# A change to a kernel

A Trainium2 kernel in raw Bass. Each change is traced through the code before it is run; then its result is given, and at the end why.

## The inputs

From the reference program:

~~~python
D_MODEL = 1024
BATCH = 1
SEQ = 512
DEPTH = 2
DEC_BATCH = 8
DEC_SEQ = 8
PAST_LEN = 2048
PAGE_SIZE = 128
N_MIXERS = 2
N_MLA_LAYERS = (DEPTH + N_MIXERS - 1) // N_MIXERS
N_SSM_LAYERS = DEPTH // N_MIXERS
N_HEADS = 16
D_NOPE = 64
D_ROPE = 32
D_V = 64
Q_LORA = 512
KV_LORA = 256
ROPE_THETA = 10000.0
Q_BLOCK = 128
D_IN_MLA = Q_LORA + KV_LORA + D_ROPE
GROUP_SIZE = 16
N_GROUPS = D_MODEL // GROUP_SIZE
STATE_DIM = 64
DT_MIN = 1e-3
DT_MAX = 1e-1
D_FF = 4 * D_MODEL
EPS = 1e-6
kernel_name = "hybrid_mla_s5_decoder_step"
~~~

The reference program's inputs, by name, type and shape:

~~~text
x_prompt: float32 [1, 512, 1024]
x_sample: float32 [8, 8, 1024]
cache_ckv: float32 [1, 160, 128, 256]
cache_kpe: float32 [1, 160, 128, 32]
state_ssm_re: float32 [1, 8, 64, 64]
state_ssm_im: float32 [1, 8, 64, 64]
page_table: int32 [8, 16]
norm_mix: float32 [2, 1024]
norm_mlp: float32 [2, 1024]
norm_final: float32 [1024]
mla_w_in: float32 [1, 1024, 800]
mla_q_norm: float32 [1, 512]
mla_kv_norm: float32 [1, 256]
mla_w_q_up: float32 [1, 512, 1536]
mla_w_kv_up: float32 [1, 256, 2048]
mla_w_o: float32 [1, 1024, 1024]
ssm_a_re: float32 [1, 64, 64]
ssm_a_im: float32 [1, 64, 64]
ssm_log_dt: float32 [1, 64]
ssm_b_re: float32 [1, 64, 64, 16]
ssm_b_im: float32 [1, 64, 64, 16]
ssm_c_re: float32 [1, 64, 16, 64]
ssm_c_im: float32 [1, 64, 16, 64]
ssm_d: float32 [1, 1024]
ssm_w_glu: float32 [1, 1024, 2048]
mlp_w1: float32 [2, 1024, 4096]
mlp_w2: float32 [2, 4096, 1024]
~~~

## The kernel

This version passes the check below. Parts that the changes do not touch are left out, as marked.

~~~python
from contextlib import ExitStack
import math
import concourse.bass as bass
from concourse import mybir
from concourse.alu_op_type import AluOpType as ALU
F32 = mybir.dt.float32
F32R = mybir.dt.float32r
BF16 = mybir.dt.bfloat16
I32 = mybir.dt.int32
ACT = mybir.ActivationFunctionType
AX = mybir.AxisListType
ds = bass.ds
P = 128
D = 1024
KT = D // P
SEQ, DEC_B, DEC_Q = 512, 8, 8
NS = DEC_B * DEC_Q
N = SEQ + NS
HALF = N // 2
HEADS, NOPE, ROPE, DV = 16, 64, 32, 64
QL_D, KV_D = 512, 256
HD = NOPE + ROPE
SCALE = HD ** -0.5
PAIRS = HEADS // 2
BLK = SEQ // P
PAGES, PAGE = 16, 128
# ... lines 27 to 33 left out
NC = N // T
PC = SEQ // T
SEG = 32
# ... lines 37 to 44 left out
HI, LO = 0, 1
# ... lines 46 to 49 left out
CREDIT = 1
class Tally:
    def __init__(self, sem):
        self.sem, self.n, self.i, self.stride, self.k = sem, 0, None, 0, 0
    def add(self, k=1):
# ... lines 55 to 62 left out
    def enter(self, i, stride):
        self.i, self.stride, self.k = i, stride, 0
    def leave(self, count):
        assert self.k == self.stride, (self.k, self.stride)
        self.n += count * self.stride
        self.i = None
def build(nc, I, O):
    ctx = ExitStack()
    with ctx:
        def sb(name, shape, dt=F32):
            return ctx.enter_context(nc.sbuf_tensor(name, shape, dt))
        def sem(name):
            return ctx.enter_context(nc.semaphore(name))
# ... lines 76 to 80 left out
        side, hR = sb_with_parts("side", [P, 2 * KT * N], [P, KT, 2, N], F32R)
# ... lines 82 to 88 left out
        ropeq = sb("ropeq", [P, N])
        ropek = sb("ropek", [P, N])
# ... lines 91 to 95 left out
        sq = sb("sq", [P, 2, N])
        kpR = sb("kpR", [P, N])
        acc = sb("acc", [P, N])
        rstd = sb("rstd", [P, N])
        tmpa = sb("tmpa", [P, 2, N])
# ... lines 101 to 105 left out
        def view(n):
            offset[0] += n
            assert offset[0] <= 18432, offset[0]
            return arena[:, offset[0] - n:offset[0]]
# ... lines 110 to 114 left out
        ckvT = view(2 * N).rearrange("p (r n) -> p r n", r=2)
        QL = view(2 * 1024).rearrange("p (r n) -> p r n", r=2)
        QPE = view(1024)
        OLT = view(2 * 1024).rearrange("p (r b n) -> p r b n", r=2, b=DEC_B)
        flat_c = view(2048)
        cq_tail = flat_z[:, offset[0] - HALF:offset[0]]
        CN = flat_c.rearrange("p (b n) -> p b n", b=DEC_B)
# ... lines 122 to 136 stand in the diff
        probT = view(2 * SEQ).rearrange("p (a t n) -> p a t n", a=2, t=BLK)
        offset[0] = mark - 1024
        SW = PAST + DEC_Q
        KP3 = cut_view(PAGES * 3 * ROPE).rearrange("p (g z n) -> p g z n", g=PAGES, z=3)
# ... lines 141 to 145 left out
        S = view(2 * SW).rearrange("p (a n) -> p a n", a=2)
# ... lines 147 to 154 left out
        KP0 = wraw[:, 1, :, :].rearrange("p k n -> p (k n)").rearrange("p (g n) -> p g n", n=ROPE)
# ... lines 156 to 181 left out
        view = in_arena
        U = flat_h.rearrange("p (g c) -> p g c", g=GROUPS)
        X = view(SEGS * GP * 2 * SEG).rearrange("p (s q a j) -> p s q a j", s=SEGS, a=2, j=SEG)
# ... lines 185 to 197 left out
        bank01 = ctx.enter_context(nc.psum_tensor("bank01", [P, 2, 512], F32))
        bank23 = ctx.enter_context(nc.psum_tensor("bank23", [P, 2, 512], F32))
        bank45 = ctx.enter_context(nc.psum_tensor("bank45", [P, 2, 512], F32))
        bank67 = ctx.enter_context(nc.psum_tensor("bank67", [P, 2, 512], F32))
# ... lines 202 to 208 stand in the diff
        HDR = nc.dram_tensor("s5_input", (D, T, NC), F32, kind="Internal").ap()
        ones_set = sem("ones_set")
        waited = sem("waited")
        const_in = sem("const_in")
# ... lines 213 to 231 left out
        var_ready = sem("var_ready")
        rstd_ready = sem("rstd_ready")
        h_ready = sem("h_ready")
# ... lines 235 to 238 left out
        pstep = sem("pstep")
# ... lines 240 to 252 stand in the diff
        kp3_hi, kp3_sb, new_hi, new_sb, qh_ready = (sem("kp3_hi"), sem("kp3_sb"), sem("new_hi"), sem("new_sb"),
# ... lines 254 to 263 left out
        y_made, yt_done, yt_sb, ca_made, kd_done, kd_sb = (sem("y_made"), sem("yt_done"), sem("yt_sb"),
                                                           sem("ca_made"), sem("kd_done"), sem("kd_sb"))
# ... lines 266 to 290 left out
        H_CKV, H_MIX1 = 0, 2
# ... lines 292 to 297 left out
        def halves(t):
            return t.rearrange("p (a n) -> p a n", a=2)
# ... lines 300 to 308 left out
        w_qup = I["mla_w_q_up"][0].rearrange("(k p) n -> p k n", p=P)
# ... lines 310 to 316 left out
        def apart(eng):
            eng.sem_inc(waited, 1)
# ... lines 319 to 324 left out
        def physical(eng, i, par, g):
            at = i * (2 * PAGES) + (par * PAGES + g)
# ... lines 327 to 334 stand in the diff
            def load_block(n, src, slot=None):
                slot = n % RAW if slot is None else slot
# ... lines 337 to 344 left out
            for half in range(2):
                cols = slice(half * (D // 2), (half + 1) * (D // 2))
# ... lines 347 to 356 left out
            sp.dma_start(ropek[64:128, :], I["c_ropek"]).then_inc(const_in, 16)
            sp.dma_start(ropeq[64:128, :], I["c_ropeq"]).then_inc(const_in, 16)
# ... lines 359 to 365 stand in the diff
            sp.wait_ge(w_lo, 3)
            c0 = QL_D + KV_D
# ... lines 368 to 381 stand in the diff
                    apart(sp)
                for a in range(2):
                    sp.dma_start(CSD[:, a, ds(c * QC, QC), :],
                                 CA[:, a, :, 1:9, :].rearrange("p q k o -> p q (k o)")).then_inc(cs_out, 16)
                sp.wait_ge(yt_sb, c + 1 + CREDIT)
                if not isinstance(c, int):
                    apart(sp)
                sp.dma_start(BSTD[:, ds(c * QC, QC), :, :], bstc[:, :, :, :]).then_inc(bs_out, 16)
                sp.wait_ge(kd_sb, c + 1 + CREDIT)
                if not isinstance(c, int):
                    apart(sp)
                for r in range(T):
                    s = T - 1 - r
                    sp.dma_start(KD[GS * r:GS * r + GS, ds(c * 8, 8), :].rearrange("i g n -> g i n"),
# ... lines 396 to 404 stand in the diff
                    dst = pages[:, 0, g, :] if isinstance(g, int) else\
# ... lines 406 to 418 stand in the diff
            def load_pages(i, par):
                at = [physical(sp, i, par, g) for g in range(PAGES)]
# ... lines 421 to 499 left out
        def _(pool):
# ... lines 501 to 507 left out
            def rest_of_weights(p):
                pool.wait_ge(wq_hi, p + 1)
                if not isinstance(p, int):
                    apart(pool)
                for h in range(2):
                    for to, at, n in ((0, 0, HD), (96, 80, 16), (112, 64, 16)):
                        pool.tensor_tensor(wqL[:, :, h, to:to + n], wq_raw[h][:, :, at:at + n],
                                           wqH[:, :, h, to:to + n].bitcast(F32), ALU.subtract).then_inc(wq_lo, 1)
# ... lines 516 to 522 left out
            for j, (x, y) in enumerate(((0, 0), (1, 1), (0, 1), (1, 0))):
                pool.tensor_tensor(tw(j), f(x), Bn[:, y, :, :], ALU.mult).then_inc(pstep, 1)
            pool.wait_ge(pstep, 4)
# ... lines 526 to 536 stand in the diff
                        .unsqueeze(3).to_broadcast(shape)
                    tv = lambda j: tp[:, j, 0:QC * n * GS].rearrange("p (z a b) -> p z a b", a=n, b=GS)
                    b = [t.unsqueeze(2).to_broadcast(shape) for t in (b_re, b_im)]
# ... lines 540 to 542 left out
                pool.wait_ge(ca_made, p * 2 + CREDIT)
# ... lines 544 to 557 left out
                apart(pool)
                pool.wait_ge(cs_out, p * 32 + CREDIT)
# ... lines 560 to 573 stand in the diff
                    apart(pool)
# ... lines 575 to 635 left out
        def _(pe):
            for s in (t_done, pv_done, sc_done, dt_done, ov_done, olt_done, uk_done, yt_done, kd_done):
                pe.sem_inc(s, CREDIT)
            def transpose(out, in_, rows=None):
                k = in_.shape[0]
                b = in_.base_partition()
                return pe.transpose(out, in_, ident[b:b + k, b:b + k])
# ... lines 643 to 724 left out
            for m in range(1, 7):
# ... lines 726 to 745 left out
                if m == 6:
                    pe.wait_ge(var_ready, 1)
                    turn_powers()
                pe.wait_ge(tile_free, T_A + max(m - 2, 0))
# ... lines 750 to 765 stand in the diff
                pe.wait_ge(p_sb, p * 8 + (u + 1 + CREDIT))
                for t in range(blk + 1):
                    ins = transpose(bank23[:, u % 2, t * P:(t + 1) * P], probs[u % 3][:, t * P:(t + 1) * P])
# ... lines 769 to 774 stand in the diff
                        ins = pe.matmul(bank45[64 * h:64 * h + 64, 0, blk * P:(blk + 1) * P],
                                        V[:, t, 64 * h:64 * h + 64], probT[:, h, t, :],
                                        start=(t == 0), stop=(t == blk))
# ... lines 778 to 785 stand in the diff
            def chunk_lags(p):
                pe.wait_ge(yt_sb, p + 1 + CREDIT)
                pe.wait_ge(ca_made, p * 2 + 2 + CREDIT)
                pe.wait_ge(bbD_sb, p * 2 + 3)
                for a in range(2):
                    for q in range(QC):
                        ins = pe.matmul(bank7[2 * GS * q:2 * GS * (q + 1), 0:P],
                                        bbD[:, a, q, :],
# ... lines 794 to 867 stand in the diff
                    pe.wait_ge(page_in[par][g // 2], b * 32 + 32 * par)
                if g == 0:
                    if first:
# ... lines 871 to 883 left out
            def group_scores(b, par, g):
                n = DEC_Q if g == 8 else 256
                bank = bank45[:, g % 2, 0:n]
# ... lines 887 to 891 left out
                cols = slice(new, new + DEC_Q) if isinstance(b, int) else ds(new, DEC_Q)
                first = True
                for wp, parts in PASSES:
                    for xp in parts:
                        for r in range(2):
                            rhs = cT[g % 3][:, xp, r, :] if g < 8 else ckvN[:, xp, r, cols]
                            pe.matmul(bank, QLb[:, par, wp, r, :], rhs, start=first, stop=False)
                            first = False
# ... lines 900 to 1143 left out
        def _(act):
            for s in (sig_ready, o_sb, p_exp, sc_sb, dt_a, yt_sb):
                act.sem_inc(s, CREDIT)
            def copy(out, in_, scale=1.0):
                return act.activation(out, in_, ACT.Copy, scale=scale)
# ... lines 1149 to 1190 left out
            def cut_block(n, raw=None, place=None):
                raw = n % RAW if raw is None else raw
                place = n % CUT if place is None else place
                q = n // RAW if isinstance(n, int) else None
                act.wait_ge(w_loaded[raw], loads(n, raw))
                if not (isinstance(n, int) and n < CUT):
# ... lines 1197 to 1203 stand in the diff
                ins.then_inc(wq_hi, 1)
            def cut_tokens(dst, ready, r0):
                for k in range(KT):
                    act.wait_ge(ready, r0 + k + 1 if r0 is not None else 1)
                    act.activation(dst[:, k, HI, :], hT[:, k, :], ACT.Copy).then_inc(h_hi, 1)
# ... lines 1209 to 1219 left out
            for m in range(6):
# ... lines 1221 to 1230 left out
                if m < 2:
                    copy(halves(ckvT[:, m, :]), src).then_inc(tile_free, 1)
                else:
                    act.activation(halves(cqH[:, m - 2, :]), src, ACT.Identity,
                                   scale=vecs[:, V_Q + m - 2:V_Q + m - 1]).then_inc(cq_hi, 1)
                if m < 2:
                    c_turned(m)
# ... lines 1238 to 1244 stand in the diff
                if m == 4:
                    cut_queries_of(0)
# ... lines 1247 to 1254 left out
            def unit_exp(p, u):
                n = (UNITS[u][1] + 1) * P
                act.wait_ge(nm_ready, p * 8 + (u + 1))
                act.activation(score_banks[u % 3][:, 0:n], score_banks[u % 3][:, 0:n], ACT.Exp,
                               bias=stat[:, u % 3:u % 3 + 1],
                               accum_out=stat[:, 3 + u % 3:4 + u % 3]).then_inc(p_exp, 1)
            def unit_turned(p, u):
                blk = UNITS[u][1]
                act.wait_ge(t_done, p * 8 + (u + 1 + CREDIT))
                act.wait_ge(pv_done, p * 8 + (u // 2 * 2 + CREDIT))
                copy(probT[:, u % 2, 0:blk + 1, :].rearrange("p t n -> p (t n)"), bank23[:, u % 2, 0:(blk + 1) * P])\
                    .then_inc(pt_sb, 1)
            def heads_out(p):
                act.wait_ge(pv_done, p * 8 + 8 + CREDIT)
                copy(hT[:, ds(p, 1), 0:SEQ].rearrange("p o n -> p (o n)"), bank45[:, 0, :]).then_inc(o_sb, 2)
# ... lines 1270 to 1302 stand in the diff
                    act.wait_ge(sc_done, ring_free(b, g))
                copy(cT[g % 3][:, HI, :, :].rearrange("p r n -> p (r n)"), bank01[:, g % 2, :]).then_inc(ct_hi, 1)
                if g % 2 == 0:
                    copy(kpT3[0:3 * ROPE, g % 3, :], bank23[0:3 * ROPE, 1, 0:256]).then_inc(kt_a, 1)
            def cut_keys(b, par):
                if isinstance(b, int) and b < 2:
                    act.wait_ge(keys0_in, 16 * 2 * PAGES)
# ... lines 1310 to 1314 left out
            def cut_queries(b, par):
                cols = slice(b * P, (b + 1) * P) if isinstance(b, int) else ds(b * P, P)
# ... lines 1317 to 1348 left out
            def probs_out(b, j):
# ... lines 1350 to 1352 left out
                if j < 4:
                    copy(PT[:, 4 * j:4 * j + 4, :].rearrange("p g n -> p (g n)"), bank6[:, :]).then_inc(dt_a, 1)
# ... lines 1355 to 1360 stand in the diff
                ins = copy(kpeN3[ROPE * z:ROPE * z + ROPE, :], kpR[64:96, SEQ:N])
# ... lines 1362 to 1520 left out
        def _(dve):
# ... lines 1522 to 1524 left out
            def own(ins):
                step.add()
                return ins.then_inc(dstep, 1)
            def settle():
                dve.wait_ge(dstep, step.now())
# ... lines 1530 to 1653 left out
            dve.tensor_scalar(v0e[:, SEQ:N], bank45[:, 1, 0:NS], EPS / D, EPS * EPS, ALU.mult, ALU.add).then_inc(rows_sb, 1)
            add_square(Q_CQ, 0)
            rest_of_latent(0)
            powers(2)
# ... lines 1658 to 1664 stand in the diff
            powers(4)
# ... lines 1666 to 1686 left out
            bank = in_banks[6 % 3]
            own(tt(halves(tmpa[64:96, 0, :]), bank[64:96, :, 0:HALF], halves(ropek[64:96, :]), ALU.mult))
            tt(halves(tmpa[64:96, 1, :]), bank[96:128, :, 0:HALF], halves(ropek[96:128, :]), ALU.mult)\
                .then_inc(tile_free, 1)
            latent_rstd(1, QL_D)
# ... lines 1692 to 1701 stand in the diff
            dve.wait_ge(pw_sb, 1)
            own(dve.tensor_copy(a8[:, 0, :], PW[:, 8, :]))
            own(dve.tensor_copy(a8[:, 1, :], PW[:, 17, :]))
            settle()
# ... lines 1706 to 1760 stand in the diff
                dve.wait_ge(kp3_hi, b + 1)
                tt(KP3[:, :, 2, :], KP[:, par, :, :], KP3[:, :, 0, :].bitcast(F32), ALU.subtract).then_inc(kp3_sb, 1)
            def rest_of_queries(b, par):
                dve.wait_ge(qh_ready, b + 1)
                cols = slice(b * P, (b + 1) * P) if isinstance(b, int) else ds(b * P, P)
# ... lines 1766 to 2088 left out
    arrays, ins, outs = {}, {}, {}
# ... lines 2090 to 2092 left out
        ins[name] = nc.dram_tensor(f"in_{name}", a.shape, mybir.dt.from_np(a.dtype), kind="ExternalInput").ap()
# ... lines 2094 to 2098 left out
~~~

## The check

Each version is built for the chip and then run in the instruction-level simulator with its race detector on. The run must end, and the outputs must be finite and agree with the reference within bounds. A version can fail by a data race, a semaphore race, a deadlock, NaN or inf, wrong values, a read of memory that it has not written, or a refusal by the build. The simulator fills memory that was never written with NaN and refuses most reads of bytes that still belong to an earlier tile.

## Change 1, to the kernel above

~~~diff
--- before.py
+++ after.py
@@ -122,15 +122,17 @@
         Cp = view(2 * GP * GS).rearrange("p (a q i) -> p a q i", a=2, q=GP)
         mark = offset[0]
         cqH = cut_view(4 * N).rearrange("p (r n) -> p r n", r=4)
-        qT = view(2 * N).rearrange("p (h n) -> p h n", h=2)
-        kT = view(2 * SEQ).rearrange("p (h n) -> p h n", h=2)
+        qT = [view(2 * N).rearrange("p (h n) -> p h n", h=2), sq[:, :, :]]
+        kT = [t.rearrange("p (h n) -> p h n", h=2)
+              for t in (view(2 * SEQ), tmpa.rearrange("p a n -> p (a n)")[:, 0:2 * SEQ])]
         V = view(BLK * P).rearrange("p (t n) -> p t n", t=BLK)
         wqH = cut_view(4 * 2 * P).rearrange("p (k h n) -> p k h n", k=4, h=2)
         wqL = wR[:, 1].rearrange("p a k n -> p (a k n)")[:, 0:1024].rearrange("p (k h n) -> p k h n", k=4, h=2)
         wq_raw = [wraw[:, s].rearrange("p k n -> p (k n)")[:, N:N + 4 * HD].rearrange("p (k n) -> p k n", k=4) for s in (0, 3)]
         cq_lo = [[wrawR[:, at + HALF * a:at + HALF * a + HALF] for a in range(2)] for at in (3 * 1024, 0, 2 * 1024, 2 * 1024 + N)]
         cq_lo[3][1] = cq_tail
-        wkv = view(2 * 2 * P).rearrange("p (r c h n) -> p r c h n", r=2, c=2, h=2)
+        wkv = [t.rearrange("p (r c h n) -> p r c h n", r=2, c=2, h=2) for t in (view(2 * 2 * P), side[:, 8704:9216])]
+        swapped_part = ropek[64:96, 0:2 * NS].rearrange("p (h n) -> p h n", h=2)
         ukT = view(4 * P).rearrange("p (a n) -> p a n", a=4)
         probs_area = view(2 * SEQ)
         probs = [probs_area[:, 0:SEQ], probs_area[:, SEQ:2 * SEQ], side[:, 8192:8192 + SEQ]]
@@ -202,7 +204,7 @@
         bank6, bank7 = bank67[:, 0, :], bank67[:, 1, :]
         pair = [bank01, bank23]
         in_banks = [bank01, bank23, bank67]
-        score_banks = [bank01[:, 0, :], bank01[:, 1, :], bank6[:, :]]
+        score_banks = [bank01[:, 0, :], bank01[:, 1, :], bank45[:, 1, :]]
         BSTD = nc.dram_tensor("s5_in_to_state", (P, GP, 2, P), F32, kind="Internal").ap()
         CSD = nc.dram_tensor("s5_state_to_out", (P, 2, GP, P), F32, kind="Internal").ap()
         KD = nc.dram_tensor("s5_in_to_out", (P, GROUPS, P), F32, kind="Internal").ap()
@@ -240,13 +242,13 @@
         dprep = sem("dprep")
         kpe_raw = sem("kpe_raw")
         nat_done, nat_sb = sem("nat_done"), sem("nat_sb")
-        hw_in, wq_hi, wq_lo, cq_hi = sem("hw_in"), sem("wq_hi"), sem("wq_lo"), sem("cq_hi")
-        q_done, qn_sb, qr_sb = sem("q_done"), sem("qn_sb"), sem("qr_sb")
+        hw_in, wq_in, wq_hi, wq_lo, cq_hi = (
+            [sem("hw_in0"), sem("hw_in1")], sem("wq_in"), sem("wq_hi"), sem("wq_lo"), sem("cq_hi"))
+        q_done, qn_sb = sem("q_done"), sem("qn_sb")
         k_done, k_sb, v_done, v_sb = sem("k_done"), sem("k_sb"), sem("v_done"), sem("v_sb")
         uk_done, uk_sb, ql_done, ql_sb = sem("uk_done"), sem("uk_sb"), sem("ql_done"), sem("ql_sb")
         s_done, nm_ready, p_exp, p_sb = sem("s_done"), sem("nm_ready"), sem("p_exp"), sem("p_sb")
         t_done, pt_sb, pv_done, o_sb = sem("t_done"), sem("pt_sb"), sem("pv_done"), sem("o_sb")
-        tab_in = sem("tab_in")
         page_in = [[sem(f"page_in{a}{c}") for c in range(4)] for a in range(2)]
         page0_in, keys0_in = sem("page0_in"), sem("keys0_in")
         keys_in = [sem(f"keys_in{a}") for a in range(2)]
@@ -327,8 +329,12 @@
             return eng.value_load(ptab[0:1, at:at + 1] if isinstance(at, int) else ptab[0:1, ds(at, 1)],
                                   min_val=0, max_val=I["cache_ckv"].shape[1] - 1)
         UNITS = [(h, blk) for blk in range(BLK) for h in range(2)]
-        def before(u, ring):
-            return max(u - ring + 1, 0)
+        def ring_of_units(p, u):
+            if u >= 3:
+                return p * 8 + (u - 2) + CREDIT
+            if isinstance(p, int) and p == 0:
+                return None
+            return p * 8 + ((7, 8, 6)[u] - 8) + CREDIT
         block = ctx.enter_context(nc.Block())
         @block.sync
         def _(sp):
@@ -359,7 +365,7 @@
             sp.dma_start(cmask[:, :], I["c_cmask"]).then_inc(const_in, 16)
             sp.dma_start(nmask[:, :], I["c_nmask"]).then_inc(const_in, 16)
             sp.dma_start(ptab[:, :], I["page_table"].rearrange("a b -> (a b)").rearrange("(o n) -> o n", o=1))\
-                .then_inc(tab_in, 16)
+                .then_inc(const_in, 16)
             for m in (4, 5):
                 load_block(m, col(w_in, 0, IN_COL[m]))
             sp.wait_ge(w_hi, 3)
@@ -368,14 +374,15 @@
             sp.dma_start(wraw[:, 2, :, 64:96], w_in[:, :, c0:c0 + 32]).then_inc(w_loaded[2], 16)
             sp.dma_start(wraw[:, 2, :, 96:112], w_in[:, :, c0 + 16:c0 + 32]).then_inc(w_loaded[2], 16)
             sp.dma_start(wraw[:, 2, :, 112:128], w_in[:, :, c0:c0 + 16]).then_inc(w_loaded[2], 16)
-            def pair_weights(p):
+            def query_weights(p):
                 for h in range(2):
-                    sp.dma_start(wq_raw[h], w_qup[:, :, ds(p * (2 * HD) + h * HD, HD)]).then_inc(hw_in, 16)
+                    sp.dma_start(wq_raw[h], w_qup[:, :, ds(p * (2 * HD) + h * HD, HD)]).then_inc(wq_in, 16)
+            def pair_weights(p, par):
                 for r in range(2):
                     for c in range(2):
-                        sp.dma_start(wkv[:, r, c, :, :],
+                        sp.dma_start(wkv[par][:, r, c, :, :],
                                      w_kvup[:, r, ds(p * (2 * P), 2 * P)].rearrange("p (h c n) -> p c h n", h=2, c=2)
-                                     [:, c]).then_inc(hw_in, 16)
+                                     [:, c]).then_inc(hw_in[par], 16)
             def chunk_out(c):
                 sp.wait_ge(ca_made, c * 2 + 2 + CREDIT)
                 if not isinstance(c, int):
@@ -396,9 +403,11 @@
                                  kdc[:, P - GS * s:2 * P - GS * s]).then_inc(kd_out, 16)
             sp.wait_ge(w_hi, 5)
             sp.wait_ge(w_lo, 5)
-            pair_weights(0)
-            sp.wait_ge(tab_in, 16)
+            query_weights(0)
+            pair_weights(0, 0)
+            sp.wait_ge(const_in, 16 * 5)
             sp.wait_ge(blk_done, B_B)
+            pair_weights(1, 1)
             def first_pages(p):
                 for j in range(2):
                     g = p * 2 + j
@@ -406,13 +415,35 @@
                         pages[:, 0, ds(g, 1), :].rearrange("p o n -> p (o n)")
                     sp.dma_start(dst, I["cache_ckv"][0][ds(physical(sp, 0, 0, g), 1)].rearrange("o p n -> (o p) n"))\
                         .then_inc(page0_in, 16)
-            with sp.Fori(0, PAIRS - 1) as p:
-                sp.wait_ge(uk_done, p + 1 + CREDIT)
+                for j in range(4):
+                    g = p * 4 + j
+                    sp.dma_start(KP0[:, ds(g, 1), :].rearrange("p o n -> p (o n)"),
+                                 I["cache_kpe"][0][ds(physical(sp, 0, 0, g), 1)].rearrange("o p n -> (o p) n"))\
+                        .then_inc(keys0_in, 16)
+            def loads_of_pair(p, par):
+                sp.wait_ge(v_done, p + 1)
                 apart(sp)
-                pair_weights(p + 1)
+                pair_weights(p + 2, par)
+                chunk_out(p - 1)
+                sp.wait_ge(wq_lo, p * 6 + 12)
+                apart(sp)
+                query_weights(p + 2)
                 first_pages(p)
-                chunk_out(p)
-            first_pages(PAIRS - 1)
+            sp.wait_ge(wq_hi, 1)
+            sp.wait_ge(wq_lo, 6)
+            query_weights(1)
+            sp.wait_ge(v_done, 1)
+            pair_weights(2, 0)
+            sp.wait_ge(wq_lo, 12)
+            query_weights(2)
+            first_pages(0)
+            loads_of_pair(1, 1)
+            with sp.Fori(0, PAIRS // 2 - 2) as i:
+                loads_of_pair(i * 2 + 2, 0)
+                loads_of_pair(i * 2 + 3, 1)
+            for p in (PAIRS - 2, PAIRS - 1):
+                chunk_out(p - 1)
+                first_pages(p)
             sp.wait_ge(q_done, 2 * PAIRS)
             for m in (0, 1, 3):
                 load_block(B_B + m, col(w_o, 0, m))
@@ -526,11 +557,11 @@
             pool.tensor_tensor(bb[:, 0], tw(0), tw(1), ALU.subtract).then_inc(bb_made, 1)
             pool.tensor_tensor(bb[:, 1], tw(2), tw(3), ALU.add).then_inc(bb_made, 1)
             pool.wait_ge(bb_made, 2)
-            pool.wait_ge(tab_in, 16)
+            pool.wait_ge(const_in, 16 * 5)
             pool.wait_ge(blk_done, B_B)
-            def chunk_of_pair(p):
-                if not isinstance(p, int):
-                    rest_of_weights(p)
+            def chunk_of_pair(p, last=False):
+                if not last:
+                    rest_of_weights(p + 1)
                 def chunk_product(n, out, b_re, b_im):
                     shape = [P, QC, n, GS]
                     pw = lambda a: PW[:, 9 * a:9 * a + n, ds(p * QC, QC)].rearrange("p k q -> p q k")\
@@ -560,14 +591,10 @@
                 apart(pool)
                 pool.tensor_tensor(CA[:, 0].rearrange("p q k o -> p (q k o)"), t[0], t[1], ALU.add).then_inc(ca_made, 1)
                 pool.tensor_tensor(CA[:, 1].rearrange("p q k o -> p (q k o)"), t[2], t[3], ALU.subtract).then_inc(ca_made, 1)
-                for j in range(4):
-                    g = p * 4 + j
-                    pool.dma_start(KP0[:, ds(g, 1), :].rearrange("p o n -> p (o n)"),
-                                   I["cache_kpe"][0][ds(physical(pool, 0, 0, g), 1)].rearrange("o p n -> (o p) n"))\
-                        .then_inc(keys0_in, 16)
             chunk_of_pair(0)
-            with pool.Fori(1, PAIRS) as p:
+            with pool.Fori(1, PAIRS - 1) as p:
                 chunk_of_pair(p)
+            chunk_of_pair(PAIRS - 1, True)
             def load_keys(i, par):
                 pool.wait_ge(kp3_sb, i * 2 + (par - 1))
                 if not isinstance(i, int):
@@ -750,16 +777,19 @@
                 block_mm(B_A + m, in_banks[m % 3], from_h, True, True)
             pe.wait_ge(pw_sb, 1)
             sum_squares(1, Q_MLP0)
-            pe.wait_ge(const_in, 16 * 4)
+            pe.wait_ge(const_in, 16 * 5)
             pe.wait_ge(tile_free, T_B)
             pe.wait_ge(mask_cut, 2)
-            def unit_scores(p, u):
+            def unit_scores(p, par, u):
                 h, blk = UNITS[u]
-                pe.wait_ge(p_sb, p * 8 + (before(u, 3) + CREDIT))
+                if u < 2:
+                    pe.wait_ge(qn_sb, p * 4 + (2 * u + 2))
+                    pe.wait_ge(k_sb, p * 2 + (u + 1))
+                if ring_of_units(p, u) is not None:
+                    pe.wait_ge(p_sb, ring_of_units(p, u))
                 n = (blk + 1) * P
                 bank = score_banks[u % 3]
-                pe.matmul(bank[:, 0:n], qT[0:HD, h, blk * P:(blk + 1) * P], kT[0:HD, h, 0:n],
-                          start=True, stop=False)
+                pe.matmul(bank[:, 0:n], qT[par][:, h, blk * P:(blk + 1) * P], kT[par][:, h, 0:n], start=True, stop=False)
                 pe.matmul(bank[:, blk * P:n], ident16[:, :], cmask16[:, :], start=False, stop=True).then_inc(s_done, 1)
             def unit_turn(p, u):
                 h, blk = UNITS[u]
@@ -769,6 +799,9 @@
                 ins.then_inc(t_done, 1)
             def pair_values(p, u):
                 blk = UNITS[u][1]
+                if u == 0:
+                    pe.wait_ge(v_sb, p + 1)
+                    pe.wait_ge(o_sb, p * 2 + CREDIT)
                 pe.wait_ge(pt_sb, p * 8 + (u + 2))
                 for t in range(blk + 1):
                     for h in range(2):
@@ -778,8 +811,7 @@
                 ins.then_inc(pv_done, 2)
             def chunk_turn(p):
                 pe.wait_ge(y_made, p * 2 + 2 + CREDIT)
-                pe.wait_ge(ql_sb, p * 4 + 4 + CREDIT)
-                for a, bank in enumerate((bank45[:, 1, :], bank7)):
+                for a, bank in enumerate((bank6, bank7)):
                     for q in range(QC):
                         ins = transpose(bank[:, q * P:(q + 1) * P], Y[:, a, q, :])
                 ins.then_inc(yt_done, 1)
@@ -794,74 +826,111 @@
                                         CA[:, a, q, 0:8, :].rearrange("p k o -> p (k o)"),
                                         start=(a == 0), stop=(a == 1))
                 ins.then_inc(kd_done, 1)
-            def keys_product(p):
-                pe.wait_ge(hw_in, p * 96 + 96)
+            def keys_product(p, par):
+                pe.wait_ge(hw_in[par], (p - par) * 32 + 64)
                 for r in range(2):
-                    ins = pe.matmul(bank6[:, :], wkv[:, r, 0, :, :].rearrange("p h n -> p (h n)"), ckvT[:, r, 0:SEQ],
+                    ins = pe.matmul(bank6[:, :], wkv[par][:, r, 0, :, :].rearrange("p h n -> p (h n)"), ckvT[:, r, 0:SEQ],
                                     start=(r == 0), stop=(r == 1))
                 ins.then_inc(k_done, 1)
-            def pair_of_heads(p, last):
-                pe.wait_ge(hw_in, p * 96 + 96)
+            def query_product(p, h, banks):
                 pe.wait_ge(wq_lo, p * 6 + 6)
-                for h in range(2):
-                    for a in range(2):
-                        cols = slice(a * HALF, (a + 1) * HALF)
-                        for j, (w, x) in enumerate(((wqH, HI), (wqH, LO), (wqL, HI))):
-                            for k in range(4):
-                                ins = pe.matmul(pair[h][:, a, 0:HALF], w[:, k, h, :], cqH[:, k, cols] if x == HI else cq_lo[k][a],
-                                                start=(j == k == 0), stop=(j == 2 and k == 3))
-                    ins.then_inc(q_done, 1)
-                pe.wait_ge(h_ready, H_CKV + 2)
-                pe.wait_ge(var_ready, 2)
-                if isinstance(p, int) and p == 0:
-                    keys_product(p)
-                pe.wait_ge(qn_sb, p * 2 + 1)
-                pe.wait_ge(qr_sb, p * 2 + 1)
-                pe.wait_ge(k_sb, p * 2 + 1)
-                pe.wait_ge(kpe_raw, 1)
-                unit_scores(p, 0)
-                pe.wait_ge(o_sb, p * 2 + CREDIT)
-                pe.wait_ge(yt_sb, p + CREDIT)
+                for a in range(2):
+                    cols = slice(a * HALF, (a + 1) * HALF)
+                    for j, (w, x) in enumerate(((wqH, HI), (wqH, LO), (wqL, HI))):
+                        for k in range(4):
+                            ins = pe.matmul(banks[:, a, 0:HALF], w[:, k, h, :], cqH[:, k, cols] if x == HI else cq_lo[k][a],
+                                            start=(j == k == 0), stop=(j == 2 and k == 3))
+                ins.then_inc(q_done, 1)
+            def values_product(par):
                 for t in range(BLK):
                     for r in range(2):
-                        ins = pe.matmul(bank45[:, 1, t * P:(t + 1) * P], ckvT[:, r, t * P:(t + 1) * P],
-                                        wkv[:, r, 1, :, :].rearrange("p h n -> p (h n)"), start=(r == 0), stop=(r == 1))
+                        ins = pe.matmul(bank7[:, t * P:(t + 1) * P], ckvT[:, r, t * P:(t + 1) * P],
+                                        wkv[par][:, r, 1, :, :].rearrange("p h n -> p (h n)"), start=(r == 0), stop=(r == 1))
                 ins.then_inc(v_done, 1)
+            def turn_up_keys(par, bank):
                 for h in range(2):
                     for r in range(2):
-                        ins = transpose(bank45[0:NOPE, 0, (2 * h + r) * P:(2 * h + r + 1) * P], wkv[:, r, 0, h, :])
+                        ins = transpose(bank[0:NOPE, (2 * h + r) * P:(2 * h + r + 1) * P], wkv[par][:, r, 0, h, :])
                 ins.then_inc(uk_done, 1)
-                pe.wait_ge(qn_sb, p * 2 + 2)
-                pe.wait_ge(qr_sb, p * 2 + 2)
-                pe.wait_ge(k_sb, p * 2 + 2)
-                unit_scores(p, 1)
+            def latent_queries(p, par):
                 pe.wait_ge(uk_sb, p + 1)
-                pe.wait_ge(ql_sb, p * 4 + CREDIT)
-                pe.wait_ge(kd_sb, p + CREDIT)
+                pe.wait_ge(qn_sb, p * 4 + 4)
                 for h in range(2):
                     for r in range(2):
-                        ins = pe.matmul(bank7[:, (2 * h + r) * NS:(2 * h + r + 1) * NS], ukT[0:NOPE, 2 * h + r, :],
-                                        qT[0:NOPE, h, SEQ:N], start=True, stop=True)
+                        ins = pe.matmul(bank6[:, (2 * h + r) * NS:(2 * h + r + 1) * NS], ukT[0:NOPE, 2 * h + r, :],
+                                        qT[par][0:NOPE, h, SEQ:N], start=True, stop=True)
                 ins.then_inc(ql_done, 1)
-                for u in range(8):
-                    if u + 2 < 8:
-                        unit_scores(p, u + 2)
-                    if u == 4:
-                        chunk_turn(p)
-                    if u == 6 and not last:
-                        keys_product(p + 1)
-                    if u == 7:
-                        chunk_lags(p)
-                    unit_turn(p, u)
-                    if u == 2:
-                        pe.wait_ge(v_sb, p + 1)
-                    if u >= 2 and u % 2 == 0:
-                        pair_values(p, u - 2)
+            def pair_of_heads(p, par, first=False, last=False):
+                unit_turn(p, 0)
+                unit_turn(p, 1)
+                unit_scores(p, par, 4)
+                if not first:
+                    pe.wait_ge(v_sb, p + 1)
+                    chunk_lags(p - 1)
+                if not last:
+                    pe.wait_ge(ql_sb, p * 4 + 4 + CREDIT)
+                    keys_product(p + 1, 1 - par)
+                unit_scores(p, par, 5)
+                unit_turn(p, 2)
+                pair_values(p, 0)
+                unit_scores(p, par, 6)
+                unit_turn(p, 3)
+                if not last:
+                    pe.wait_ge(k_sb, p * 2 + 4)
+                    if first:
+                        pe.wait_ge(v_sb, 1)
+                    else:
+                        pe.wait_ge(kd_sb, p + CREDIT)
+                    query_product(p + 1, 0, bank67)
+                unit_scores(p, par, 7)
+                unit_turn(p, 4)
+                pair_values(p, 2)
+                unit_turn(p, 5)
+                if not last:
+                    pe.wait_ge(qn_sb, p * 4 + 6)
+                    query_product(p + 1, 1, bank67)
+                unit_turn(p, 6)
+                pair_values(p, 4)
+                if not last:
+                    if first:
+                        pe.wait_ge(kpe_raw, 2)
+                    unit_scores(p + 1, 1 - par, 0)
+                unit_turn(p, 7)
+                if not last:
+                    unit_scores(p + 1, 1 - par, 1)
+                    pe.wait_ge(qn_sb, p * 4 + 8)
+                else:
+                    pe.wait_ge(ql_sb, 4 * PAIRS + CREDIT)
+                    pe.wait_ge(kd_sb, PAIRS - 1 + CREDIT)
+                chunk_turn(p)
+                if not last:
+                    unit_scores(p + 1, 1 - par, 2)
                 pair_values(p, 6)
-            pair_of_heads(0, False)
-            with pe.Fori(1, PAIRS - 1) as p:
-                pair_of_heads(p, False)
-            pair_of_heads(PAIRS - 1, True)
+                if not last:
+                    unit_scores(p + 1, 1 - par, 3)
+                    pe.wait_ge(yt_sb, p + 1 + CREDIT)
+                    turn_up_keys(1 - par, bank6)
+                    values_product(1 - par)
+                    latent_queries(p + 1, 1 - par)
+            for h in range(2):
+                query_product(0, h, pair[h])
+            pe.wait_ge(h_ready, H_CKV + 2)
+            pe.wait_ge(var_ready, 2)
+            keys_product(0, 0)
+            turn_up_keys(0, bank45[:, 0, :])
+            values_product(0)
+            pe.wait_ge(kpe_raw, 1)
+            for u in range(3):
+                unit_scores(0, 0, u)
+            pe.wait_ge(k_sb, 2)
+            latent_queries(0, 0)
+            unit_scores(0, 0, 3)
+            pair_of_heads(0, 0, first=True)
+            with pe.Fori(0, PAIRS // 2 - 1) as i:
+                pair_of_heads(i * 2 + 1, 1)
+                pair_of_heads(i * 2 + 2, 0)
+            pair_of_heads(PAIRS - 1, 1, last=True)
+            chunk_lags(PAIRS - 1)
             def turn_pages(b, par, g):
                 first = isinstance(b, int) and b == 0
                 if g % 2 == 0 and not first:
@@ -1197,7 +1266,9 @@
                     act.wait_ge(blk_done, n - CUT + 1)
                 act.activation(wR[:, place, HI, :, :], wraw[:, raw, :, :], ACT.Copy).then_inc(w_hi, 1)
             def cut_queries_of(p):
-                act.wait_ge(hw_in, p * 96 + 96)
+                act.wait_ge(wq_in, p * 32 + 32)
+                if not (isinstance(p, int) and p == 0):
+                    act.wait_ge(q_done, p * 2)
                 for h in range(2):
                     for to, at, n in ((0, 0, HD), (96, 80, 16), (112, 64, 16)):
                         ins = act.activation(wqH[:, :, h, to:to + n], wq_raw[h][:, :, at:at + n], ACT.Copy)
@@ -1238,7 +1309,7 @@
                 if m == 2:
                     act.wait_ge(r0_stat, 2)
                     act.activation(stat[:, BLK + 1:2 * BLK + 2], stat[:, BLK + 1:2 * BLK + 2], ACT.Sqrt).then_inc(r0_root, 1)
-                    act.wait_ge(const_in, 16 * 4)
+                    act.wait_ge(const_in, 16 * 5)
                     act.wait_ge(head_in, 16 * 7)
                     copy(ident16[:, :], ident[:, :]).then_inc(mask_cut, 1)
                     copy(cmask16[:, :], cmask[:, :]).then_inc(mask_cut, 1)
@@ -1270,33 +1341,57 @@
             def chunk_turned(p):
                 act.wait_ge(yt_done, p + 1 + CREDIT)
                 act.wait_ge(bs_out, p * 16 + CREDIT)
-                for a, bank in enumerate((bank45[:, 1, :], bank7)):
+                for a, bank in enumerate((bank6, bank7)):
                     ins = copy(bstc[:, :, a, :], bank.rearrange("p (q n) -> p q n", q=QC))
                 ins.then_inc(yt_sb, 1)
+            def chunk_inputs(p):
                 act.wait_ge(kd_done, p + CREDIT)
                 for half in range(2):
                     rows = slice(64 * half, 64 * half + 64)
                     copy(bbD[rows, :, :, GS * half:GS * half + GS], bb[rows, :, ds(p * QC, QC), :]).then_inc(bbD_sb, 1)
-            def pair_of_heads(p, last):
+            def keys_out(p, par):
                 act.wait_ge(k_done, p + 1)
-                copy(kT[0:NOPE, 0, :], bank6[0:NOPE, :]).then_inc(k_sb, 1)
-                copy(kT[0:NOPE, 1, :], bank6[NOPE:P, :]).then_inc(k_sb, 1)
+                for h in range(2):
+                    copy(kT[par][0:NOPE, h, :], bank6[64 * h:64 * h + 64, :]).then_inc(k_sb, 1)
+            def up_keys_out(p, bank):
                 act.wait_ge(uk_done, p + 1 + CREDIT)
-                copy(ukT[0:NOPE, :, :].rearrange("p a n -> p (a n)"), bank45[0:NOPE, 0, :]).then_inc(uk_sb, 1)
-                unit_exp(p, 0)
-                unit_exp(p, 1)
-                for u in range(8):
-                    unit_turned(p, u)
-                    if u + 2 < 8:
-                        unit_exp(p, u + 2)
-                    if u == 1 and not last:
-                        cut_queries_of(p + 1)
-                    if u == 5:
-                        chunk_turned(p)
+                copy(ukT[0:NOPE, :, :].rearrange("p a n -> p (a n)"), bank[0:NOPE, :]).then_inc(uk_sb, 1)
+            def pair_of_heads(p, par, last=False):
+                if not last:
+                    cut_queries_of(p + 1)
+                unit_exp(p, 3)
+                unit_turned(p, 0)
+                unit_turned(p, 1)
+                if not last:
+                    keys_out(p + 1, 1 - par)
+                unit_exp(p, 4)
+                unit_exp(p, 5)
+                unit_turned(p, 2)
+                unit_turned(p, 3)
+                unit_exp(p, 6)
+                unit_turned(p, 4)
+                unit_exp(p, 7)
+                unit_turned(p, 5)
+                chunk_inputs(p)
+                unit_turned(p, 6)
+                unit_turned(p, 7)
+                if not last:
+                    unit_exp(p + 1, 0)
+                chunk_turned(p)
+                if not last:
+                    unit_exp(p + 1, 1)
+                    unit_exp(p + 1, 2)
+                    up_keys_out(p + 1, bank6)
                 heads_out(p)
-            with act.Fori(0, PAIRS - 1) as p:
-                pair_of_heads(p, False)
-            pair_of_heads(PAIRS - 1, True)
+            keys_out(0, 0)
+            up_keys_out(0, bank45[:, 0, :])
+            for u in range(3):
+                unit_exp(0, u)
+            pair_of_heads(0, 0)
+            with act.Fori(0, PAIRS // 2 - 1) as i:
+                pair_of_heads(i * 2 + 1, 1)
+                pair_of_heads(i * 2 + 2, 0)
+            pair_of_heads(PAIRS - 1, 1, last=True)
             def pages_turned(b, par, g):
                 act.wait_ge(ct_done, b * 8 + (g + 1))
                 if not (isinstance(b, int) and b == 0 and g < 3):
@@ -1355,6 +1450,7 @@
                 else:
                     copy(PTN[0:DEC_Q, :], bank6[0:DEC_Q, 0:P]).then_inc(dt_a, 1)
             act.wait_ge(ql_sb, 4 * PAIRS + CREDIT)
+            act.wait_ge(ca_made, 2 * PAIRS + CREDIT)
             cut_keys(0, 0)
             copy(ckvN[:, HI, :, :], ckvT[:, :, SEQ:N])
             for z in range(3):
@@ -1658,7 +1754,7 @@
             cut_rest(5)
             add_square(Q_CQ + 1, 1)
             rest_of_latent(1)
-            dve.wait_ge(const_in, 16 * 4)
+            dve.wait_ge(const_in, 16 * 5)
             dve.wait_ge(rows_done, 2)
             tt(ropek[64:128, 0:SEQ], ropek[64:128, 0:SEQ], bank45[64:128, 0, :], ALU.mult)
             tt(ropek[64:128, SEQ:N], ropek[64:128, SEQ:N], bank45[64:128, 1, 0:NS], ALU.mult).then_inc(rows_sb, 1)
@@ -1692,10 +1788,14 @@
             dve.wait_ge(tile_free, T_B)
             own(tt(kpR[64:96, :], tmpa[64:96, 0, :], tmpa[64:96, 1, :], ALU.add))
             settle()
-            for h in range(2):
-                ins = dve.tensor_copy(kT[64:96, h, :], kpR[64:96, 0:SEQ])
-            ins.then_inc(kpe_raw, 1)
+            def rotary_keys(par):
+                for at in (64, 96):
+                    ins = dve.tensor_copy(kT[par][at:at + ROPE, :, :],
+                                          kpR[64:96, 0:SEQ].unsqueeze(1).to_broadcast([ROPE, 2, SEQ]))
+                ins.then_inc(kpe_raw, 1)
+            rotary_keys(0)
             dve.wait_ge(rstd_ready, 2)
+            own(dve.tensor_scalar(ropeq[0:NOPE, :], rstd[0:NOPE, :], SCALE, None, ALU.mult))
             own(tt(ropeq[64:128, :], ropeq[64:128, :], rstd[64:128, :], ALU.mult))
             own(dve.tensor_reduce(same[:, :], ident.rearrange("p (j o) -> p o j", o=GS), AX.X, ALU.add))
             own(dve.memset(kdc[:, 0:P], 0.0))
@@ -1706,55 +1806,86 @@
             def unit_max(p, u):
                 n = (UNITS[u][1] + 1) * P
                 dve.wait_ge(s_done, p * 8 + (u + 1))
-                dve.wait_ge(p_exp, p * 8 + (before(u, 3) + CREDIT))
+                if ring_of_units(p, u) is not None:
+                    dve.wait_ge(p_exp, ring_of_units(p, u))
                 dve.tensor_reduce(stat[:, u % 3:u % 3 + 1], score_banks[u % 3][:, 0:n], AX.X, ALU.max, negate=True)\
                     .then_inc(nm_ready, 1)
             def unit_scale(p, u):
                 n = (UNITS[u][1] + 1) * P
                 dve.wait_ge(p_exp, p * 8 + (u + 1 + CREDIT))
-                dve.wait_ge(t_done, p * 8 + (before(u, 3) + CREDIT))
+                if ring_of_units(p, u) is not None:
+                    dve.wait_ge(t_done, ring_of_units(p, u))
                 c = u % 3
                 own(dve.reciprocal(stat[:, 32 + c:33 + c], stat[:, 3 + c:4 + c]))
                 settle()
                 dve.tensor_scalar(probs[c][:, 0:n], score_banks[c][:, 0:n], stat[:, 32 + c:33 + c], None, ALU.mult)\
                     .then_inc(p_sb, 1)
-            with dve.Fori(0, PAIRS) as p:
-                step.enter(p, 4 + 8)
+            def queries_out(p, par, h, banks):
+                dve.wait_ge(q_done, p * 2 + (h + 1))
+                tt(halves(qT[par][:, h, :]), banks[:, :, 0:HALF], halves(ropeq[:, :]), ALU.mult).then_inc(qn_sb, 1)
+                tt(swapped_part[:, h, :], banks[96:128, 1, HALF - NS:HALF], ropeq[96:128, SEQ:N], ALU.mult).then_inc(qn_sb, 1)
+            def rotary_rows(p, par):
+                dve.wait_ge(qn_sb, p * 4 + 4)
                 for h in range(2):
-                    dve.wait_ge(q_done, p * 2 + (h + 1))
-                    dve.scalar_tensor_tensor(out=halves(qT[0:NOPE, h, :]), in0=pair[h][0:NOPE, :, 0:HALF], scalar=SCALE,
-                                             in1=halves(rstd[0:NOPE, :]), op0=ALU.mult, op1=ALU.mult).then_inc(qn_sb, 1)
-                    own(tt(halves(tmpa[64:96, 0, :]), pair[h][64:96, :, 0:HALF], halves(ropeq[64:96, :]), ALU.mult))
-                    own(tt(halves(tmpa[64:96, 1, :]), pair[h][96:128, :, 0:HALF], halves(ropeq[96:128, :]), ALU.mult))
-                    settle()
-                    tt(qT[64:96, h, :], tmpa[64:96, 0, :], tmpa[64:96, 1, :], ALU.add).then_inc(qr_sb, 1)
-                    dve.wait_ge(qr_sb, p * 2 + (h + 1))
-                unit_max(p, 0)
+                    tt(QPE[0:ROPE, :].rearrange("p (t h) -> p t h", h=HEADS)[:, :, ds(p * 2 + h, 1)],
+                       qT[par][64:96, h, SEQ:N].unsqueeze(2), swapped_part[:, h, :].unsqueeze(2), ALU.add).then_inc(ql_sb, 1)
+            def latent_queries(p):
+                dve.wait_ge(ql_done, p + 1)
                 for h in range(2):
-                    dve.tensor_copy(QPE[0:ROPE, :].rearrange("p (t h) -> p t h", h=HEADS)[:, :, ds(p * 2 + h, 1)],
-                                    qT[64:96, h, SEQ:N].unsqueeze(2)).then_inc(ql_sb, 1)
-                unit_max(p, 1)
-                def latent_queries():
-                    dve.wait_ge(ql_done, p + 1)
-                    for h in range(2):
-                        dve.tensor_copy(QL[:, :, :].rearrange("p r (t h) -> p r t h", h=HEADS)[:, :, :, ds(p * 2 + h, 1)],
-                                        bank7[:, 2 * h * NS:(2 * h + 2) * NS].rearrange("p (r t o) -> p r t o", r=2, o=1))\
-                            .then_inc(ql_sb, 1)
-                for u in range(8):
-                    unit_scale(p, u)
-                    if u + 2 < 8:
-                        unit_max(p, u + 2)
-                    if u == 0:
-                        latent_queries()
-                    if u == 1:
-                        dve.wait_ge(v_done, p + 1)
-                        dve.tensor_copy(V[:, :, :].rearrange("p t n -> p (t n)"), bank45[:, 1, :]).then_inc(v_sb, 1)
+                    dve.tensor_copy(QL[:, :, :].rearrange("p r (t h) -> p r t h", h=HEADS)[:, :, :, ds(p * 2 + h, 1)],
+                                    bank6[:, 2 * h * NS:(2 * h + 2) * NS].rearrange("p (r t o) -> p r t o", r=2, o=1))\
+                        .then_inc(ql_sb, 1)
+            def values_out(p):
+                dve.wait_ge(v_done, p + 1)
+                dve.wait_ge(pv_done, p * 8 + CREDIT)
+                dve.tensor_copy(V[:, :, :].rearrange("p t n -> p (t n)"), bank7[:, :]).then_inc(v_sb, 1)
+            def lags_out(p):
                 dve.wait_ge(kd_done, p + 1 + CREDIT)
                 dve.wait_ge(kd_out, p * (16 * T) + CREDIT)
                 dve.scalar_tensor_tensor(out=kdc[:, P:P + GS], in0=same[:, :], scalar=vecs[:, ds(p + V_D, 1)],
                                          in1=bank7[:, 0:GS], op0=ALU.mult, op1=ALU.add)
                 dve.tensor_copy(kdc[:, P + GS:2 * P], bank7[:, GS:P]).then_inc(kd_sb, 1)
-                step.leave(PAIRS)
+            def pair_of_heads(p, par, first=False, last=False):
+                unit_max(p, 2)
+                unit_max(p, 3)
+                unit_scale(p, 1)
+                unit_scale(p, 2)
+                values_out(p)
+                latent_queries(p)
+                unit_scale(p, 3)
+                unit_max(p, 4)
+                if not first:
+                    lags_out(p - 1)
+                unit_max(p, 5)
+                unit_scale(p, 4)
+                unit_max(p, 6)
+                unit_scale(p, 5)
+                if not last:
+                    queries_out(p + 1, 1 - par, 0, bank67)
+                unit_max(p, 7)
+                unit_scale(p, 6)
+                unit_scale(p, 7)
+                if not last:
+                    queries_out(p + 1, 1 - par, 1, bank67)
+                    unit_max(p + 1, 0)
+                    unit_scale(p + 1, 0)
+                    unit_max(p + 1, 1)
+                    rotary_rows(p + 1, 1 - par)
+            for h in range(2):
+                queries_out(0, 0, h, pair[h])
+            unit_max(0, 0)
+            rotary_keys(1)
+            unit_scale(0, 0)
+            unit_max(0, 1)
+            rotary_rows(0, 0)
+            pair_of_heads(0, 0, first=True)
+            with dve.Fori(0, PAIRS // 2 - 1) as i:
+                step.enter(i, 2 * 8)
+                pair_of_heads(i * 2 + 1, 1)
+                pair_of_heads(i * 2 + 2, 0)
+                step.leave(PAIRS // 2 - 1)
+            pair_of_heads(PAIRS - 1, 1, last=True)
+            lags_out(PAIRS - 1)
             dve.wait_ge(s_done, 8 * PAIRS)
             dve.wait_ge(t_done, 8 * PAIRS + CREDIT)
             def rest_of_keys(b, par):
~~~

### Trace

1. Hunks in order.
- Views: `qT`, `kT` and `wkv` become two-entry lists. The second entries lie on `sq`, `tmpa` and `side[:, 8704:9216]`; `swapped_part` lies on `ropek[64:96]`.
- Score ring: the third bank moves from bank6 to `bank45[:, 1, :]`.
- Semaphores: `hw_in` is split by parity, `wq_in` is new, `qr_sb` and `tab_in` go (`const_in` now ends at 80), and `before` becomes `ring_of_units`.
- SP: query and pair weights are loaded separately; chunk output is one pair late; SP takes the KP0 loads.
- Pool: `rest_of_weights(p + 1)` moves ahead; the KP0 loads leave.
- PE: scores contract over 128 rows; `pair_of_heads` is reordered and pipelined across pairs through bank6/bank7.
- ACT: new order of `unit_exp`, `unit_turned`, `keys_out`, `chunk_inputs`, `chunk_turned`.
- DVE: `rotary_keys`, `queries_out`, `rotary_rows`, `lags_out`, new order.

2. Do the new views fit, and are all 128 contraction rows written? `side` has 2*8*576 = 9216 columns, so 8704:9216 ends exactly at its edge, and probs[2] ends at 8704. `kT[par]` gets rows 0:64 from `keys_out` and rows 64:96 and 96:128 from `rotary_keys(par)`. `qT[par]` gets all 128 rows from `queries_out`. `ropeq[0:64]` is written as `rstd * SCALE` and settled before use. PE waits for `qn_sb`, `k_sb` and `kpe_raw` 1, then 2. In `rotary_rows` both SBUF inputs start at partition 64. These rows are covered.

3. Weights. `hw_in[par]` must reach `(p - par) * 32 + 64`: p=0 gives 64, p=2 gives 128, p=7 with par 1 gives 256; each load adds 64. A reload waits for `v_done` p+1, and `values_product` is the last PE reader of that slot. `wq_in` rises 32 per pair, and the reload waits for `wq_lo` p*6+12, which follows both raw readers of pair p+1. `cut_queries_of(p)` waits for `q_done` 2p before overwriting wqH. All closed.

4. Loop trips. SP covers pairs 0, 1, then 2..5 (i=0,1), then 6 and 7, so `first_pages` runs eight times and `keys0_in` reaches 32*16, as `cut_keys` expects. DVE, ACT and PE loop over i=0..2, giving pairs 1..6. The DVE body calls `unit_scale` eight times per pair, which matches `step.enter(i, 2 * 8)`.

5. Score ring. Bank 0 serves units 0, 3, 6, bank 1 serves 1, 4, 7, and bank 2 serves 2, 5. For u<3 `ring_of_units` gives counts 7, 8, 6 of the previous pair, which are units 6, 7 and 5. For u=5 it gives p*8+3, unit 2. The ring is right.

6. bank6/bank7. `keys_product(p+1)` waits for `ql_sb` 4p+4, which frees the latent queries. The first query product waits for `k_sb` 2p+4 and `v_sb` or `kd_sb`, the second for `qn_sb` 4p+6, and `chunk_turn` for `qn_sb` 4p+8. `turn_up_keys` and `values_product` wait for `yt_sb` p+1, and `latent_queries` for `uk_sb`. In the last pair the `ql_sb` and `kd_sb` waits stand in. Each reuse has its wait.

7. probT. `unit_turned(p, u)` waits for `pv_done` p*8 + u//2*2, so units 2 and 3 write after `pair_values(p, 0)`. `V` is rewritten after `pv_done` p*8. Both close.

8. bank23, the transpose target: `unit_turn` writes `bank23[:, u % 2, ...]`, and ACT's `unit_turned` reads the same half. What keeps `unit_turn(p, 2)` from overwriting half 0 before `unit_turned(p, 0)` has copied it? By line numbers the function is wholly visible, and its only wait is `pe.wait_ge(p_sb, p * 8 + (u + 1 + CREDIT))`; it has none on `pt_sb`.

9. In the old code an indirect chain held it. ACT ran `unit_turned(p, u)` and then `unit_exp(p, u + 2)`. So `p_sb` for unit 2 needed `p_exp` for unit 2, which followed `unit_turned(p, 0)` on ACT.

10. The new ACT order is exp 0, 1, 2 (before the pair body), then exp 3, turned 0, turned 1, keys_out, exp 4, exp 5, turned 2, turned 3, exp 6, turned 4, exp 7. Exp 2 now precedes turned 0, so `p_sb` for unit 2 says nothing about that copy.

11. Does another PE wait before `unit_turn(p, 2)` reach past turned 0? The PE order is turn 0, turn 1, scores 4 (`p_sb` unit 1), `chunk_lags(p-1)`, `keys_product(p+1)`, scores 5 (`p_sb` unit 2), turn 2.
- `chunk_lags(p-1)` needs `yt_sb` p and `bbD_sb` 2p+1, both from ACT's previous pair.
- `keys_product` needs `ql_sb` 4p+4. On DVE that follows unit_scale 2 and `values_out`, whose `pv_done` p*8 is also the previous pair's.
- `hw_in` comes through SP and `v_done`.
- `k_sb` 2p+4, which would imply turned 0 and 1, is awaited only after turn 3. `pt_sb` p*8+2 is awaited in `pair_values(p, 0)`, issued after turn 2.

Nothing orders the pair. At p=0, turn 2 writes columns 0:384 of half 0 if blk=2; that needs correcting.

12. Correction: UNITS[2] has blk=1, so turn 2 writes columns 0:256, and turned 0 reads 0:128. The overlap stands, in one bank and all quadrants. The Trainium skill's PSUM page says a TensorE write beside a ScalarE read of one bank and quadrant is a collision, with no arbitration.

13. The other even units: turn 4 waits for `p_sb` unit 4, hence exp 4, before turned 2; the latest `pt_sb` awaited is p*8+2. Turn 6 needs exp 6, before turned 4, with `pt_sb` p*8+4; `qn_sb` 4p+6 follows unit_scale 5 only. Both are likewise open. The odd turns 3, 5, 7 follow `pair_values` 0, 2, 4, which wait for `pt_sb` 2, 4, 6, and are closed. Turn 0 of the next pair follows `pair_values(p, 6)` and `pt_sb` p*8+8.

14. Deadlock. `chunk_out(p-1)` needs `kd_sb` p, made in pair p from `chunk_lags(p-1)`, which needs only the earlier `yt_sb`. `rest_of_weights(p+1)` needs `wq_hi` p+2, whose load was issued in the previous SP turn. No cycle appears in the printed lines; Pool lines 544 to 557 are left out.

15. Weighing: values, counts and the other buffer reuses hold. The unordered transposes into bank23 against ACT's copies occur in every pair, starting with turn 2 of pair 0, and a race detector should meet that first. Engine timing might keep the accesses apart, but no semaphore does. The forecast is a data race on bank23.

Verdict before the run: it fails with a data race (chance of passing: 13 in 100).

### Result

The version failed with a data race.

~~~text
PsumBankConflict: PSUM bank conflict (core 0): PE WRITE(bank23) and the earlier Activation READ(bank23) both use PSUM bank 2, partitions 0-31, and nothing orders them: the earlier instruction is Activation instruction #88 and engine PE is only synchronized with Activation instructions through #80.
Prior Instruction I-10426 : ACT Activation wait:S[pv_done]>=1 out=[dt.float32@arena_set+17408:[[18432, 128], [1, 128]]] in=[dt.float32@bank23_set:[[1024, 128], [1, 128]], 0, 1, 0] func=ActivationFunctionType.Copy  update:S[pt_sb]++1
Current Instruction I-4709 :  PE Matmult wait:S[p_sb]>=4 out=[dt.float32@bank23_set:[[1024, 128], [1, 128]]] in=[dt.float32@ident_set:[[128, 128], [1, 128]], dt.float32@side_set+8192:[[9216, 128], [1, 128]]] start_tensor_calc=True stop_tensor_calc=True is_transpose=True tile_size=(128, 128) tile_position=(0, 0) 
~~~

## Trying a fix

Steps 8 to 13 found this fault. PE's `p_sb>=4` read of `side_set+8192` is unit 2's transpose; Activation #88 is unit 0's copy, while PE knows Activation only through #80. A repair needs `pt_sb` in `unit_turn`, covering units 4 and 6 too.

~~~diff
--- before.py
+++ after.py
@@ -795,4 +795,6 @@
                 h, blk = UNITS[u]
                 pe.wait_ge(p_sb, p * 8 + (u + 1 + CREDIT))
+                if u >= 2:
+                    pe.wait_ge(pt_sb, p * 8 + (u - 1))
                 for t in range(blk + 1):
                     ins = transpose(bank23[:, u % 2, t * P:(t + 1) * P], probs[u % 3][:, t * P:(t + 1) * P])
~~~

`pt_sb` carries no credit, so p*8+u-1 counts the copy of unit u-2, the last reader of that half of bank23. Units 0 and 1 follow the earlier pair's p*8+8. The awaited copies need only transposes, scores and `pair_values` that PE has already issued, so no cycle appears. The remaining risk is a second race hidden in left-out Pool lines or in the later decode code. Chance of passing: 80 in 100.

The patched version passed the check.

The patched version passed, so the `pt_sb` wait cures the fault; it was not run on a chip. At units 3, 5 and 7 it repeats a wait that an earlier `pair_values` makes, so no order is added there. The forecast's "need only transposes, scores and `pair_values`" is false: ACT also waits for `wq_in` and `k_done`, and its exps for `nm_ready`. No run tested units 4 and 6 alone.

## Why change 1 failed

A half of bank23 may be written again only after ACT's copy out of it has finished, and `pt_sb`, incremented by that copy, is what says so. Before the change ACT's order, `unit_turned(p, u)` and then `unit_exp(p, u + 2)`, made `p_sb` carry it. On a chip the Trainium skill's PSUM page applies: a TensorE write beside a ScalarE read of one bank and quadrant is not arbitrated and raises an error.

The trace in hindsight. Steps 8 to 12 decided it: the sole `p_sb` wait, the lost chain through exp 2, and no other PE wait reaching turned 0. Two steps are false in a detail. Step 11's "writes columns 0:384 of half 0 if blk=2" is wrong, and step 12 corrects it; step 11 also passes over the `v_sb` and `ca_made` waits ahead of turn 2, neither of which depends on turned 0. Step 14's "needs only the earlier `yt_sb`" is false: `chunk_lags(p - 1)` also waits for `ca_made` and `bbD_sb`, and PE waits for `v_sb` p+1 before it. The failing run did not test step 14's finding of no cycle; the patched version ran to its end. Step 13 named units 4 and 6 as open too; the patched version waits there, though no message reported them.

To carry over. When a pipelined loop is reordered on one engine, list which buffer reuses were protected only by that engine's old order, and check that each, such as either bank of a two-bank PSUM tensor, is still ordered after the last reader's completion, by a wait or a chain of waits.
